# A change to a kernel

A Trainium2 kernel in raw Bass. Each change is traced through the code before it is run; then its result is given, and at the end why.

## The inputs

From the reference program:

~~~python
D_MODEL = 2048
BATCH = 1
SEQ = 256
DEPTH = 1
ATTN_HEAD_DIM = 64
D_ATTN = D_MODEL // 2
N_ATTN_HEADS = D_ATTN // ATTN_HEAD_DIM
ROT_DIM = ATTN_HEAD_DIM // 4
ROPE_THETA = 500000.0
DILATED_PATTERNS = ((128, 1), (512, 4), (2048, 16))
ATTN_BLOCK = 128
SSM_HEAD_DIM = 64
D_SSM = D_MODEL // 2
N_SSM_HEADS = D_SSM // SSM_HEAD_DIM
SSM_GROUPS = 4
SSM_STATE = 128
CONV_WIDTH = 4
SSD_CHUNK = 128
D_CONV = D_SSM + 2 * SSM_GROUPS * SSM_STATE
DT_MIN = 1e-3
DT_MAX = 1e-1
D_MIX = D_ATTN + D_SSM
D_IN = 3 * D_ATTN + D_SSM + D_CONV + N_SSM_HEADS
N_MEM = 256
N_CROSS_HEADS = 4
CROSS_HEAD_DIM = 128
D_CROSS = N_CROSS_HEADS * CROSS_HEAD_DIM
D_FF = 4 * D_MODEL
EPS = 1e-6
D_RNN = D_MODEL
RNN_BLOCKS = 16
RNN_BLOCK = D_RNN // RNN_BLOCKS
RNN_CONV = 4
LRU_C = 8.0
HEAD_DIM = 128
N_HEADS = D_MODEL // HEAD_DIM
N_KV_HEADS = 4
GROUP = N_HEADS // N_KV_HEADS
IDX_HEADS = 16
IDX_DIM = 64
TOPK_MAX = 256
Q_BLOCK = 128
ROPE_FRAC = 4
FFN_CONV = 3
LN_EPS = 1e-5
D_IN_2 = sum(SPLITS)
def setup_inputs(seed=0):
    out = dict(first_inputs(seed))
    for name, value in second_inputs(seed + 1).items():
        if name != "x":
            out[name + "_2"] = value
    return out
def setup_inputs(seed=0):
    import zlib
    import numpy as np
    out = dict(_drawn_inputs(seed))
    spreads = {}
    factors = {'g_cross': 6.183, 'g_mem': 4.419, 'g_cq': 4.916, 'g_ck': 6.498}
    for name, (base, spread) in spreads.items():
        noise = np.random.default_rng([zlib.crc32(name.encode()), seed]).standard_normal(out[name].shape)
        drawn = base * np.exp(spread * noise) if base else spread * noise
        out[name] = jnp.asarray(drawn.astype(out[name].dtype))
    for name, factor in factors.items():
        out[name] = (out[name] * factor).astype(out[name].dtype)
    return out
~~~

## The kernel

This version passes the check below. Parts that the changes do not touch are left out, as marked.

~~~python
from contextlib import ExitStack
import numpy as np
import concourse.bass as bass
from concourse import mybir
F32 = mybir.dt.float32
F32R = mybir.dt.float32r
I32 = mybir.dt.int32
ALU = mybir.AluOpType
ACT = mybir.ActivationFunctionType
AX_X = mybir.AxisListType.X
RAW = 5
RING = 4
# ... lines 13 to 62 left out
ROUNDS = [(0, 4), (4, 4), (8, 3)]
# ... lines 64 to 71 left out
    for job, c in (("z", 0), ("z", 1), ("q", 0), ("k", 0), ("v", 0), ("q", 1), ("k", 1), ("v", 1)):
# ... lines 73 to 77 left out
    for job in ("w_ck", "w_cq", "w_cv"):
# ... lines 79 to 91 left out
    for job, n in (("q2", 4), ("xr", 4), ("gr", 4), ("rnn", 4), ("att", 4), ("w_out2", 4)):
# ... lines 93 to 112 left out
class Bufs:
    def __init__(self, n, slots, wait):
        self.n, self.wait, self.load, self.booked, self.of, self.over = n, wait, [0] * slots, [], {}, {}
    def span(self, take, give):
        return range(take, max(give + self.wait, take + 1))
    def book(self, key, take, give, step, count):
        for t in self.span(take, give):
            self.load[t] += 1
            assert self.load[t] <= self.n, key
        self.booked.append((take, give, key, step, count))
    def settle(self):
        until, by = [0] * self.n, [None] * self.n
        for take, give, key, step, count in sorted(self.booked, key=lambda b: b[0]):
# ... lines 126 to 129 left out
class Plan:
    def __init__(self):
        self.grans = granules()
        self.at, self.slot, self.first, self.last = {}, [], {}, {}
        t = 0
        for g, (job, c, k, n) in enumerate(self.grans):
# ... lines 136 to 154 left out
        self.T, self.P, self.B = Bufs(NT, self.slots, 1), Bufs(NP, self.slots, 1), Bufs(NB, self.slots, 0)
    def end(self, job, c=0):
        return self.slot[self.last[job, c]]
    def count(self, job, c=0):
        return self.last[job, c] + 1
    def put(self, step, unit, slot):
        assert self.latest.get(step, 0) <= slot < self.slots, (step, unit, slot)
        self.latest[step] = slot
        self.count_of[step] = self.nth[step, unit] = self.count_of.get(step, 0) + 1
        self.due.setdefault(step, {}).setdefault(slot, []).append(unit)
    def chain(self, t, unit, steps, *bufs, apart=()):
        off = [0]
        for one, two in zip(steps, steps[1:]):
            off.append(off[-1] + (two not in ON_PE or one in ON_PE or two in apart))
# ... lines 169 to 174 left out
        for pool, key, a, i in at:
            pool.book(key, t + a, t + off[i], steps[i], self.count_of[steps[i]])
# ... lines 177 to 185 left out
    def __call__(self, step, slot):
        return self.due.get(step, {}).get(slot, ())
def norm_steps(P, n, sq):
    acc, add = None, 0
    for u, t in enumerate(sq):
# ... lines 191 to 197 left out
        else:
            was, add = add, max(t, add) + 1
            P.put(f"norm_add{n}", u, add)
            P.T.book(("norm", n, u), t, add, f"norm_add{n}", u)
            for s in range(was + 1, add + 1):
                P.T.load[s] += 1
    P.put(f"norm_add{n}", len(sq), add + 1)
    steps = ("norm_sum", "norm_rs") if n in (2, 3) else ("norm_sum", "norm_rs", "norm_spread", "norm_row")
    end = P.chain(add + 2, n, steps, (P.B, ("norm", n), "norm_sum", steps[-1]))
    for s in range(acc, add + 1):
        P.T.load[s] -= 1
    P.T.book(("norm", n, 0), acc, [t for t, x in P.due["norm_sum"].items() if n in x][0], "norm_sum", n + 1)
# ... lines 210 to 212 left out
def head_steps(P, u, t):
# ... lines 214 to 218 left out
    for H in heads(u):
        bufs += [(P.P, ("sm", H), "sm_max", "sm_tr"), (P.T, ("sm", H), "sm_copy", "sm_av"),
                 (P.B, ("sm_qk", H), "sm_qk", "sm_exp" if cross else "sm_max"),
                 (P.B, ("sm_tr", H), "sm_tr", "sm_copy"),
                 (P.B, ("sm_av", H), "sm_av", "co_l" if cross else "sm_out")]
    return P.chain(t, u, steps, *bufs, apart=("sm_tr",) if 4 <= u < 8 else ())
def ln_steps(P):
    e = [P.end("w_out2", c) for c in range(4)]
# ... lines 227 to 239 stand in the diff
            P.T.book(("ln_sq", u), sq[u], acc, "ln_acc", u)
            if u == 1:
# ... lines 242 to 247 stand in the diff
    P.T.book(("ln_sq", 0), sq[0], s1, "ln_s1", 1)
    for u in (6, 7):
        P.T.book(("ln_sq", u), sq[u], late, "ln_s2", 1)
    for i, step in enumerate(("ln_s2", "ln_stat", "ln_rows")):
        P.put(step, 0, late + i)
    P.B.book(("ln_s",), s1, late + 10, "ln_yw", 6)
    P.B.book(("ln_mean2",), late + 2, late + 5, "ln_meanrow", 1)
    for u in range(8):
# ... lines 256 to 261 left out
        if pool:
            P.T.book(("ln_y", u), take, t, "ln_hi", 2 * u + 2)
        else:
            P.put("ln_fin", u, t + 5)
            P.T.book(("ln_y", u), take, t + 5, "ln_fin", P.count_of["ln_fin"])
def res_steps(P):
    for u in range(16, 24):
        c, t = u // 2, u % 2
        end = P.end("w_down2", c)
# ... lines 271 to 281 left out
def make_plan():
    P = Plan()
    E, T, B = P.end, P.T, P.B
# ... lines 285 to 288 left out
    for u in range(8):
        P.put("norm_sq0", u, 1 + u // 2)
        add = 7 + u // 3
        if u:
            P.put("norm_add0", u, add)
            T.book(("norm", 0, u), 1 + u // 2, add, "norm_add0", u)
    P.put("norm_add0", 8, add)
    rs = P.chain(add + 1, 0, ("norm_sum", "norm_rs", "norm_spread", "norm_row"), (B, ("norm", 0), "norm_sum", "norm_row"))
    T.book(("norm", 0, 0), 1, [t for t, x in P.due["norm_sum"].items() if 0 in x][0], "norm_sum", 1)
# ... lines 298 to 301 left out
    acs = P.chain(E("dt") + 1, 0, ("dt_copy", "dt_rows", "dt_x", "dt_exp", "dt_one", "dt_ln", "dt_end", "dt_sums",
                                   "dt_acs"),
                  (T, ("dt",), "dt_copy", "dt_rows"), (B, ("dt_rows",), "dt_rows", "dt_x"),
                  (B, ("dt_sums",), "dt_sums", "dt_acs"))
# ... lines 306 to 312 left out
    for j in range(8):
        t = E("qkqk"[j // 2], j // 4) + 1 + 2 * (j % 2)
        rope.append(P.chain(t, j, ("qk_sq", "qk_sum", "qk_rs", "qk_gain", "qk_tr", "qk_copy"),
                            (T, ("qk", j), "qk_sq", "qk_tr"), (B, ("qk", j), "qk_tr", "qk_copy"), apart=("qk_tr",)))
# ... lines 317 to 334 left out
    out, sq = [], []
# ... lines 336 to 344 left out
    sq = []
# ... lines 346 to 364 left out
    sq = []
# ... lines 366 to 426 left out
        P.chain(max([s for s, x in P.due["at_mul"].items() if u in x][0], P.slot[P.first["att", 3] + u]) + 1, u,
                ("mg_hi", "mg_lo"))
# ... lines 429 to 442 left out
class Signals:
    def __init__(self, nc, ctx, plan):
        self.nc, self.ctx, self.plan, self.sems = nc, ctx, plan, {}
    def __getitem__(self, step):
        while step in SHARED:
            step = SHARED[step]
        if step not in self.sems:
            self.sems[step] = self.ctx.enter_context(self.nc.semaphore("s_" + step))
# ... lines 451 to 460 left out
    def wait_ge(self, sem, value):
        if self.seen.get(sem.name, 0) < value:
            self.seen[sem.name] = value
            self.e.wait_ge(sem, value)
# ... lines 465 to 481 left out
def program(nc, A):
    CL, CN = cst_layout()
    VL, VN = col_layout()
    P = make_plan()
    ctx = ExitStack()
    with ctx:
# ... lines 488 to 496 left out
        xT = xg[:, 16:].rearrange("p (f t) -> p f t", f=16)
# ... lines 498 to 562 left out
        def pair(x, u):
            return flat(x[:, 2 * u:2 * u + 2, :])
        def bank(job, c, b):
            return ps[2 * (P.chunks.index((job, c)) % 2) + b]
        def T(*key):
            return Ts[P.T.of[key]]
        def S(*key):
            return ps[4 + P.B.of[key]]
        def Pt(*key):
            return Ps[P.P.of[key]]
        def free_T(on, *key):
            if P.T.over[key]:
                on.wait_ge(*s(*P.T.over[key]))
# ... lines 576 to 578 left out
        def free_S(on, *key):
            if P.B.over[key]:
                on.wait_ge(*s(*P.B.over[key]))
        def root(i):
            return small[:, 16 * i:16 * i + 16]
        def weights(g):
# ... lines 585 to 590 left out
            name, chunk, first = {
# ... lines 592 to 598 left out
            if job == "w_down":
                c, first = c % 4, 8 * (c // 4)
            if job == "w_down2":
                c, first = c % 4, 2 * ROUNDS[c // 4][0]
            return A[name][chunk + c, first + k].rearrange("p k n -> p (k n)"), GRAN
        last_round = P.first["w_down2", 8]
        def slot(x, g):
# ... lines 606 to 668 left out
        def sync(e):
# ... lines 670 to 676 left out
            e.dma_start(xT[:, 2:4, :], x_in[:, 2:4, :]).then_inc(s["x1"], 16)
# ... lines 678 to 680 left out
            for f in range(4, 16, 2):
                e.dma_start(xT[:, f:f + 2, :], x_in[:, f:f + 2, :]).then_inc(s[f"x{f // 2}"], 16)
# ... lines 683 to 688 left out
            for t in range(P.slots):
# ... lines 690 to 713 left out
                if t == P.slot[P.first["w_gate2", 4]]:
# ... lines 715 to 720 left out
        def tensor(e):
            on = Waits(e)
            halved = P.last["w_out2", 3]
# ... lines 724 to 730 left out
            def token_sums(out, c, src, n, start):
                for i in range(n):
                    for k in range(2):
                        m = mm(out[:, c + k:c + k + 1], src[:, i * 256 + k * 128:i * 256 + k * 128 + 128],
                               C("ones")[:, 0:1], start=(start and i == 0 and k == 0))
                return m
            def pair_over(job, c):
# ... lines 738 to 747 left out
                elif job == "w_out_s":
                    on.wait_ge(*s("adds", 2 * c + 2))
# ... lines 750 to 769 left out
                elif job == "xr":
                    on.wait_ge(*s("xr_taps", 2 * c + 2))
                elif job == "gr":
                    on.wait_ge(*s("gr_gelu", 2 * c + 2))
                elif job == "rnn":
                    on.wait_ge(*s("rn_tanh", 2 * c + 2))
# ... lines 776 to 782 stand in the diff
                    on.wait_ge(*s("mu_taps", 2 * c + 2))
                elif c < 8:
                    on.wait_ge(*s("add3", 2 * c + 2))
                else:
                    on.wait_ge(*s("res_copy", P.nth["res_copy", 2 * c + 1]))
            def operand(job, c, k):
# ... lines 789 to 806 left out
                elif job == "w_out2" and c == 0:
                    on.wait_ge(*s("mg_lo", k + 1))
                elif job == "w_down2" and c % 4 == 0:
                    on.wait_ge(*s("mu_lo", 2 * ROUNDS[c // 4][0] + k + 1))
            def first_gran():
                out = (bank("xbc", 0, 0), bank("xbc", 0, 1))
                for i in range(2):
                    on.wait_ge(*s("x_lo", i + 1))
                    for h in range(2):
                        on.wait_ge(*part_done("lo", i, h))
                        for j in (2 * h, 2 * h + 1):
                            to = out[h][:, (j % 2) * 256:(j % 2) * 256 + 256]
                            for p, (w, o) in enumerate(((WH, XH), (WH, XL), (WL, XH))):
                                m = mm(to, tiles(slot(w, 0))[j][:, i, :], o[:, i, :], i == 0 and j % 2 == 0 and p == 0)
                m.then_inc(s["gemm"], 1)
            def residual(c, out):
                on.wait_ge(*s("add3", 10 + 2 * c))
                for t in range(2):
                    for i in range(4):
                        e.matmul(out[t][:, 128 * i:128 * i + 128], xT[:, 4 * c + i, 128 * t:128 * t + 128], C("ident"),
                                 start=i == 0, stop=True, is_transpose=True, skip_group_check=True)
            def gran(g):
                job, c, k, n = P.grans[g]
                q = P.chunks.index((job, c))
                if k == 0 and q >= 2:
                    pair_over(*P.chunks[q - 2])
                operand(job, c, k)
# ... lines 834 to 839 stand in the diff
                if job == "w_down2":
                    oh, ol = AH4, AL4
                if job == "w_out_s":
                    oh, ol = MH, ML
                passes = ((h, oh), (h, ol), (l, oh))
                out = (bank(job, c, 0), bank(job, c, 1))
# ... lines 846 to 855 left out
                elif job in MOVING:
                    for t in range(2):
                        to = out[t][:, :]
                        for i in range(2):
                            kt = (2 * k + i + 8) % 16 if job == "w_cq" else 2 * k + i
                            for p, (w, o) in enumerate(passes):
                                m = mm(to, o[:, kt, t * 128:t * 128 + 128], w[:, 512 * i:512 * i + 512],
                                       k == 0 and i == 0 and p == 0)
                elif job == "w_down2" and c >= 8:
# ... lines 865 to 867 left out
                    if g >= end - 4:
# ... lines 869 to 871 left out
                        todo = [(d // 2, n, slot(WH, n), slot(WL, n)) for n in (end - 4 + 2 * (d % 2), end - 3 + 2 * (d % 2))]
# ... lines 873 to 878 left out
                    if g >= end - 4:
                        if d == 1:
                            m.then_inc(s["ln_half"], 1)
                        elif d > 1:
                            m.then_inc(s["gemm"], 2)
                        return
                elif g == halved or g + 1 == halved:
                    last = g == halved
                    if not last:
# ... lines 888 to 898 stand in the diff
                        m.then_inc(s["ln_half"], 1)
                    return
                elif g == 1 or job == "w_gate2" and c == 0:
                    for i in range(2):
                        if g == 1:
                            on.wait_ge(*s("x_lo", i + 3))
                            on.wait_ge(*second_done("lo", i))
                        else:
                            on.wait_ge(*s("ln_lo", 2 * k + i + 1))
                        for j in range(4):
                            to = out[j // 2][:, (j % 2) * 256:(j % 2) * 256 + 256]
                            for p, (w, o) in enumerate(passes):
                                m = mm(to, tiles(w)[j][:, i, :], o[:, 2 * k + i, :],
                                       k == 0 and j % 2 == 0 and i == 0 and p == 0)
# ... lines 913 to 922 stand in the diff
                free_S(on, "norm", n)
                token_sums(S("norm", n), 0, T("norm", n, 0), 1, True).then_inc(s["norm_sum"], 1)
            def norm_spread(n):
                on.wait_ge(*s("norm_rs", n + 1))
                for k in range(2):
                    m = spread(S("norm", n)[:, 128 * k:128 * k + 128], rcol[:, 2 * n + k:2 * n + k + 1])
                m.then_inc(s["norm_spread"], 1)
            def dt_rows(_):
                on.wait_ge(*s("dt_copy", 1))
                free_S(on, "dt_rows")
# ... lines 933 to 935 left out
            def dt_sums(_):
                out, dta = S("dt_sums"), dts[:, 4, :]
                on.wait_ge(*s("dt_end", 1))
                free_S(on, "dt_sums")
# ... lines 940 to 942 left out
            def xs_pe(g):
                out = S("xs", g)
                on.wait_ge(*s("xbc_silu", g + 1))
                free_S(on, "xs", g)
# ... lines 947 to 951 left out
            def cb_pe(g):
                out = S("cb", g)
                on.wait_ge(*s("xbc_silu", 7 + g // 2))
                free_S(on, "cb", g)
                mm(out[:, 0:256], xbc[:, 8 + g, 0:128], xbc[:, 12 + g, :])
                mm(out[:, 256:384], xbc[:, 8 + g, 128:256], xbc[:, 12 + g, 128:256]).then_inc(s["cb_pe"], 1)
            def ssd_spread(u):
                out, acs = S("ssd_spread", u), dts[:, 5, :]
                on.wait_ge(*s("dt_acs", 1))
                free_S(on, "ssd_spread", u)
# ... lines 962 to 966 left out
            def ssd_y(u):
# ... lines 968 to 970 left out
                for h in two_heads:
                    free_S(on, "ssd_y", h)
# ... lines 973 to 977 left out
            def ssm_sum(g):
                on.wait_ge(*s("ssm_sq", g + 1))
                free_S(on, "ssm", g)
                token_sums(S("ssm", g), 0, T("ssm", g), 2, True).then_inc(s["ssm_sum"], 1)
# ... lines 982 to 986 left out
            def qk_tr(j):
                out, y = S("qk", j), T("qk", j)
                on.wait_ge(*s("qk_gain", j + 1))
                free_S(on, "qk", j)
# ... lines 991 to 1019 left out
            def sm_av(u):
# ... lines 1021 to 1027 left out
                for H in heads(u):
                    free_S(on, "sm_av", H)
# ... lines 1030 to 1035 left out
            def hn_tr(u):
                on.wait_ge(*s("hn_gain", u + 1))
                for t in range(2):
                    out, y = S("hn", u, t), T("hn", u, t)
                    free_S(on, "hn", u, t)
# ... lines 1041 to 1043 left out
            def kw_pe(_):
                kw, out, to = T("kw"), S("kw_dup"), S("kw_tr")
                on.wait_ge(*s("kw_copy", 1))
                free_S(on, "kw_dup")
                mm(out[:, 0:256], C("dup")[0:64, :], kw[0:64, 0:256])
                free_S(on, "kw_tr")
                for t in range(2):
                    m = tr(to[:, 80 * t:80 * t + 80], kw[0:80, t * 128:t * 128 + 128], 80)
                m.then_inc(s["kw_pe"], 1)
            def ix_qk(u):
# ... lines 1054 to 1056 left out
                for h in two_heads:
                    free_S(on, "ix", h)
# ... lines 1059 to 1064 left out
            def lru_pe(u):
                for n in (2 * u, 2 * u + 1):
# ... lines 1067 to 1069 left out
                    free_S(on, "lru", n)
                    mm(out[:, 0:256], lw[:, n % 4, 0, :], xr[:, n, :])
                    mm(out[:, 256:512], lw[:, n % 4, 1, :], xr[:, n, :]).then_inc(s["lru_pe"], 1)
            def ln_mean(_):
                on.wait_ge(*s("add2", 2))
                free_S(on, "ln_mean")
                token_sums(S("ln_mean"), 0, flat(xT[:, 0:4, :]), 4, True).then_inc(s["ln_mean"], 1)
# ... lines 1077 to 1080 left out
                m.then_inc(s["ln_mrow"], 1)
            def ln_s1(_):
                out = S("ln_s")
                on.wait_ge(*s("ln_acc", 6))
                free_S(on, "ln_s")
                token_sums(out, 0, T("ln_x"), 1, True)
# ... lines 1087 to 1099 stand in the diff
                    mm(out[:, 0:256], C("ones"), cst[:, a:a + 256])
            def ln_rows(_):
                on.wait_ge(*s("ln_stat", 1))
                for n, c in enumerate((8, 9, 10, 11)):
                    m = spread(S("ln_s")[:, 128 * n:128 * n + 128], stat[:, c:c + 1])
                m.then_inc(s["ln_rows"], 1)
                free_S(on, "ln_mean2")
# ... lines 1107 to 1165 left out
        def scalar(e):
            on = Waits(e)
            own = Tick(s["act"])
            def fn(out, x, func, **kw):
                return e.activation(out, x, func, **kw)
            def high(g):
                on.wait_ge(s[f"raw{g % RAW}"], 16 * (g // RAW + 1))
                if g >= RING:
                    on.wait_ge(s["gemm"], g - RING + 1)
# ... lines 1175 to 1177 left out
            def first_hi():
                for i in range(2):
                    on.wait_ge(s["x0" if i else "x0_first"], 16)
                    gain_high(XH, i, xT, "g_mix", i).then_inc(s["x_hi"], 1)
# ... lines 1182 to 1185 left out
            def second_hi():
                on.wait_ge(s["x1"], 16)
                for i in range(2):
                    gain_high(XH, 2 + i, xT, "g_mix", 2 + i).then_inc(s["x_hi"], 1)
                    on.wait_ge(s["raw1" if i else "raw1_first"], 16)
                    fn(second_half(slot(WH, 1), i), second_raw(i), ACT.Copy).then_inc(second_done("hi", i)[0], 1)
            def x_hi(f):
                on.wait_ge(s[f"x{f // 2}"], 16)
                for n in (f, f + 1):
                    gain_high(XH, n, xT, "g_mix", n).then_inc(s["x_hi"], 1)
            def norm_sq(n, u):
# ... lines 1197 to 1210 left out
                fn(T("norm", n, u)[:, :], pair(x, u), ACT.Square).then_inc(s[f"norm_sq{n}"], 1)
# ... lines 1212 to 1223 left out
            def xbc_tanh(u):
                on.wait_ge(*s("xbc_taps", u + 1))
                fn(T("xbc", u)[:, :], pair(xbc, u), ACT.Tanh).then_inc(s["xbc_tanh"], 1)
            def dt_copy(_):
                free_T(on, "dt")
                on.wait_ge(s["gemm"], P.count("dt"))
                fn(T("dt")[0:16, 0:256], bank("dt", 0, 0)[0:16, 0:256], ACT.Copy).then_inc(s["dt_copy"], 1)
# ... lines 1231 to 1237 left out
            def z_tanh(u):
                free_T(on, "z", u)
                on.wait_ge(*s("z_scale", u + 1))
                fn(T("z", u)[:, :], pair(zT, u), ACT.Tanh, scale=0.5).then_inc(s["z_tanh"], 1)
# ... lines 1242 to 1255 left out
            def ssm_sq(g):
                free_T(on, "ssm", g)
                on.wait_ge(*s("ssd_out", 2 * g + 2))
                fn(T("ssm", g)[:, :], pair(zT, g), ACT.Square).then_inc(s["ssm_sq"], 1)
# ... lines 1260 to 1268 left out
            def qk_sq(j):
                _, x, _ = qk_of(j)
                free_T(on, "qk", j)
                on.wait_ge(s["gemm"], P.count("qk"[j // 2 % 2], j // 4))
                fn(T("qk", j)[:, :], x[:, :], ACT.Square).then_inc(s["qk_sq"], 1)
# ... lines 1274 to 1278 left out
            def v_copy(u):
                c, t = u // 2, u % 2
                on.wait_ge(s["gemm"], P.count("v", c))
# ... lines 1282 to 1301 left out
            def sm_out(u):
                on.wait_ge(*s("sm_av", u + 1))
                if 8 <= u < 12:
                    on.wait_ge(s["gemm"], P.count("w_cv"))
# ... lines 1306 to 1308 left out
            def ma_hi(u):
                on.wait_ge(s["gemm"], P.count("v", 1))
# ... lines 1311 to 1313 left out
            def ca_hi(u):
                on.wait_ge(s["gemm"], P.count("v", 1) if u < 4 else P.count("w_out_a", 3))
                on.wait_ge(*s("adda", u + 1))
                gain_high(XH, (2 * u + 8) % 16, xT, "g_cross", 2 * u)
                gain_high(XH, (2 * u + 9) % 16, xT, "g_cross", 2 * u + 1).then_inc(s["ca_hi"], 1)
            def mem_hi(u):
                on.wait_ge(*s("ma_lo", 4))
                on.wait_ge(s["gemm"], P.count("w_out_s", 3))
                gain_high(AH2, 2 * u, memT, "g_mem", 2 * u)
                gain_high(AH2, 2 * u + 1, memT, "g_mem", 2 * u + 1).then_inc(s["mem_hi"], 1)
            def hn_sq(u):
                job = ("w_ck", "w_cq")[u]
                on.wait_ge(s["gemm"], P.count(job))
# ... lines 1327 to 1337 left out
            def cv_copy(t):
                on.wait_ge(*s("norm_rs", 3))
                on.wait_ge(s["gemm"], P.count("w_cv"))
                fn(cv[:, t, :], bank("w_cv", 0, t)[:, :], ACT.Copy, scale=rcol[:, 4 + t:5 + t]).then_inc(s["cv_copy"], 1)
            def ml_hi(u):
                on.wait_ge(*s("addc", u + 1))
                gain_high(XH, 2 * u, xT, "g_mlp", 2 * u)
                gain_high(XH, 2 * u + 1, xT, "g_mlp", 2 * u + 1).then_inc(s["ml_hi"], 1)
            def up_relu(u):
                free_T(on, "up", u)
                on.wait_ge(s["gemm"], P.count("w_up", u // 2))
                fn(T("up", u)[:, :], bank("w_up", u // 2, u % 2)[:, :], ACT.Relu).then_inc(s["up_relu"], 1)
            def up_hi(u):
                f = 2 * (u % 8)
                on.wait_ge(s["gemm"], P.count("w_co", 3) if u < 8 else P.count("w_down", 4 * (u // 8) - 1))
                on.wait_ge(*s("up_sq", u + 1))
                fn(AH2[:, f:f + 2, :], two(T("up", u)), ACT.Copy).then_inc(s["up_hi"], 1)
            def x3_hi(u):
                on.wait_ge(s["gemm"], P.count("w_up", 15))
                on.wait_ge(*s("dn", 25 + u))
                fn(XH[:, 2 * u:2 * u + 2, :], xT[:, 2 * u:2 * u + 2, :], ACT.Copy).then_inc(s["x3_hi"], 1)
# ... lines 1359 to 1364 left out
            def qi_copy(u):
                on.wait_ge(s["gemm"], P.count("qi", u // 2))
                fn(pair(qi, u), bank("qi", u // 2, u % 2)[:, :], ACT.Copy).then_inc(s["qi_copy"], 1)
            def kw_copy(_):
                free_T(on, "kw")
                on.wait_ge(s["gemm"], P.count("kiwi"))
                fn(T("kw")[0:80, 0:256], bank("kiwi", 0, 0)[0:80, 0:256], ACT.Copy).then_inc(s["kw_copy"], 1)
# ... lines 1372 to 1375 left out
            def ix_relu(u):
                on.wait_ge(*s("ix_qk", u + 1))
                for h in (2 * u, 2 * u + 1):
                    free_T(on, "ix", h)
                    m = fn(T("ix", h)[:, 0:384], S("ix", h)[:, 0:384], ACT.Relu, scale=0.125)
                m.then_inc(s["ix_relu"], 1)
            def v2_copy(t):
                on.wait_ge(s["gemm"], P.count("v2"))
                fn(v2[:, t, :], bank("v2", 0, t)[:, :], ACT.Copy).then_inc(s["v2_copy"], 1)
            def xr_tap(u):
                b = bank("xr", u // 2, u % 2)
                on.wait_ge(s["gemm"], P.count("xr", u // 2))
# ... lines 1388 to 1392 left out
            def lru_tanh(u):
                for n in (2 * u, 2 * u + 1):
                    y, x = T("lru_g", n), S("lru", n)
                    free_T(on, "lru_g", n)
# ... lines 1397 to 1416 left out
            def gr_sq(u):
                free_T(on, "gr", u)
                on.wait_ge(s["gemm"], P.count("gr", u // 2))
                fn(T("gr", u)[:, :], bank("gr", u // 2, u % 2)[:, :], ACT.Square).then_inc(s["gr_sq"], 1)
            def gr_tanh(u):
                b = T("gr", u)
                on.wait_ge(*s("gr_poly", u + 1))
                fn(b[:, :], b[:, :], ACT.Tanh, scale=float(np.sqrt(2.0 / np.pi))).then_inc(s["gr_tanh"], 1)
            def rn_tanh(u):
                free_T(on, "rn", u)
                on.wait_ge(s["gemm"], P.count("rnn", u // 2))
                fn(T("rn", u)[:, :], bank("rnn", u // 2, u % 2)[:, :], ACT.Tanh, scale=0.5).then_inc(s["rn_tanh"], 1)
            def at_tanh(u):
                free_T(on, "at", u)
                on.wait_ge(s["gemm"], P.count("att", u // 2))
                fn(T("at", u)[:, :], bank("att", u // 2, u % 2)[:, :], ACT.Tanh, scale=0.5).then_inc(s["at_tanh"], 1)
            def mg_hi(u):
                on.wait_ge(s["gemm"], P.first["att", 3] + u + 1)
                on.wait_ge(*s("at_mul", u + 1))
                fn(XH[:, 2 * u:2 * u + 2, :], xr[:, 2 * u:2 * u + 2, :], ACT.Copy, scale=0.5).then_inc(s["mg_hi"], 1)
            def ln_shiftrow(_):
# ... lines 1438 to 1446 stand in the diff
                fn(rb[:, 3, :], S("ln_mean2")[:, 0:256], ACT.Copy).then_inc(s["ln_meanrow"], 1)
            def ln_hi(u):
                y = T("ln_y", u)
                on.wait_ge(s["gemm"], P.count("w_out2", 3))
                if u == 0:
                    ln_meanrow()
                if u in ON_POOL:
                    on.wait_ge(*s("ln_sub", P.nth["ln_yw", u]))
                    for n in range(2):
                        f = 2 * u + n
                        m = fn(xT[:, f, :], y[:, 256 * n:256 * n + 256], ACT.Identity, scale=V("ln1_g", f),
# ... lines 1458 to 1460 left out
                    fn(XH[:, 2 * u:2 * u + 2, :], xT[:, 2 * u:2 * u + 2, :], ACT.Copy).then_inc(s["ln_hi"], 2)
# ... lines 1462 to 1466 left out
            def ln_fin(u):
                y = T("ln_y", u)
                on.wait_ge(*s("ln_lo", 2 * u + 2))
                for n in range(2):
                    f = 2 * u + n
                    on.wait_ge(*s("ln_y", 2 * P.nth["ln_y", u] + n - 1))
                    m = fn(xT[:, f, :], y[:, 256 * n:256 * n + 256], ACT.Identity, bias=V("ln1_b", f))
                m.then_inc(s["ln_fin"], 1)
            def res_copy(u):
                c = u // 2
                on.wait_ge(s["gemm"], P.count("w_down2", c))
                fn(res_part(u % 2, c - 8), bank("w_down2", c, u % 2)[:, :], ACT.Copy).then_inc(s["res_copy"], 1)
# ... lines 1479 to 1482 left out
            def gt_tap(u):
                x, y = bank("w_gate2", u // 2, u % 2), T("gt", u)
                free_T(on, "gt", u)
                on.wait_ge(s["gemm"], P.count("w_gate2", u // 2))
# ... lines 1487 to 1491 left out
            def gt_tanh(u):
                free_T(on, "gt_tanh", u)
                on.wait_ge(*s("gt_taps", u + 1))
                fn(T("gt_tanh", u)[:, :], T("gt", u)[:, :], ACT.Tanh).then_inc(s["gt_tanh"], 1)
            def mu_tap(u):
                x, y = bank("w_lin2", u // 2, u % 2), T("mu", u)
                free_T(on, "mu", u)
                on.wait_ge(s["gemm"], P.count("w_lin2", u // 2))
# ... lines 1500 to 1504 left out
            def mu_hi(u):
                r = u // 8
                f = 2 * (u - 2 * ROUNDS[r][0])
                if r:
                    on.wait_ge(s["gemm"], P.count("w_down2", 4 * r - 1))
# ... lines 1510 to 1512 left out
            e.dma_start(xT[:, 1, :], x_in[:, 1, :]).then_inc(s["x0"], 16)
# ... lines 1514 to 1639 left out
        def gpsimd(e):
# ... lines 1641 to 1654 left out
            def ln_acc(u):
# ... lines 1656 to 1662 left out
                on.wait_ge(*s("ln_sq", u + 1))
# ... lines 1664 to 1666 left out
                add(q[:, :], q[:, :], T("ln_sq", u)[:, :]).then_inc(s["ln_acc"], 1)
# ... lines 1668 to 1690 left out
        def vector(e):
            on = Waits(e)
            own = Tick(s["dve"])
            def tt(out, a, b, op):
                return e.tensor_tensor(out, a, b, op)
# ... lines 1696 to 1708 left out
            def first_lo():
                for i in range(2):
                    on.wait_ge(s["x_hi"], i + 1)
                    gain_low(XH, XL, i, xT, "g_mix", i).then_inc(s["x_lo"], 1)
# ... lines 1713 to 1716 left out
            def second_lo():
                for i in range(2):
                    on.wait_ge(s["x_hi"], i + 3)
                    gain_low(XH, XL, 2 + i, xT, "g_mix", 2 + i).then_inc(s["x_lo"], 1)
# ... lines 1721 to 1723 left out
            def x_lo(f):
                for n in (f, f + 1):
                    on.wait_ge(s["x_hi"], n + 1)
                    gain_low(XH, XL, n, xT, "g_mix", n).then_inc(s["x_lo"], 1)
# ... lines 1728 to 1796 left out
            def xbc_scale(u):
                free_T(on, "xbc", u)
                on.wait_ge(*s("norm_row", 1))
                on.wait_ge(s["gemm"], P.count("xbc", u // 2))
                tt(two(T("xbc", u)), two(bank("xbc", u // 2, u % 2)), twice(rb[:, 0, :]), ALU.mult).then_inc(s["xbc_scale"], 1)
# ... lines 1802 to 1805 left out
            def xbc_silu(u):
                on.wait_ge(*s("xbc_tanh", u + 1))
                stt(pair(xbc, u), T("xbc", u)[:, :], 1.0, pair(xbc, u), ALU.add, ALU.mult).then_inc(s["xbc_silu"], 1)
# ... lines 1809 to 1861 left out
            def z_scale(u):
                on.wait_ge(s["gemm"], P.count("z", u // 2))
                tt(zT[:, 2 * u:2 * u + 2, :], two(bank("z", u // 2, u % 2)), twice(rb[:, 0, :]), ALU.mult).then_inc(
                    s["z_scale"], 1)
            def z_silu(u):
                on.wait_ge(*s("z_tanh", u + 1))
                stt(pair(zT, u), T("z", u)[:, :], 1.0, pair(zT, u), ALU.add, ALU.mult).then_inc(s["z_silu"], 1)
# ... lines 1869 to 2009 left out
            def adds(u):
                on.wait_ge(s["gemm"], P.count("w_out_s", u // 2))
                tt(pair(xT, u), pair(xT, u), bank("w_out_s", u // 2, u % 2)[:, :], ALU.add).then_inc(s["adds"], 1)
# ... lines 2013 to 2016 left out
            def adda(u):
                free_T(on, "adda", u)
                on.wait_ge(*s("norm_row", 2))
                on.wait_ge(s["gemm"], P.count("w_out_a", u // 2))
                add_scaled(u, T("adda", u), bank("w_out_a", u // 2, u % 2), rb[:, 1, :]).then_inc(s["adda"], 1)
            def ca_lo(u):
                on.wait_ge(*s("ca_hi", u + 1))
                gain_low(XH, XL, (2 * u + 8) % 16, xT, "g_cross", 2 * u)
                gain_low(XH, XL, (2 * u + 9) % 16, xT, "g_cross", 2 * u + 1).then_inc(s["ca_lo"], 1)
# ... lines 2026 to 2049 left out
            def addc(u):
                on.wait_ge(s["gemm"], P.count("w_co", u // 2))
                tt(pair(xT, u), pair(xT, u), bank("w_co", u // 2, u % 2)[:, :], ALU.add).then_inc(s["addc"], 1)
            def ml_lo(u):
                on.wait_ge(*s("ml_hi", u + 1))
                gain_low(XH, XL, 2 * u, xT, "g_mlp", 2 * u)
                gain_low(XH, XL, 2 * u + 1, xT, "g_mlp", 2 * u + 1).then_inc(s["ml_lo"], 1)
            def up_sq(u):
                b = T("up", u)
                on.wait_ge(*s("up_relu", u + 1))
                stt(b[:, :], bank("w_up", u // 2, u % 2)[:, :], 0.0, b[:, :], ALU.max, ALU.mult).then_inc(s["up_sq"], 1)
# ... lines 2061 to 2063 left out
            def dn(u):
                free_T(on, "dn", u)
                on.wait_ge(*s("norm_row", 3))
                on.wait_ge(s["gemm"], P.count("w_down", u // 2))
                add_scaled(u % 8, T("dn", u), bank("w_down", u // 2, u % 2), rb[:, 0, :]).then_inc(s["dn"], 1)
            def x3_lo(u):
                on.wait_ge(*s("x3_hi", u + 1))
                pair_low(XH, XL, 2 * u, xT[:, 2 * u:2 * u + 2, :]).then_inc(s["x3_lo"], 1)
# ... lines 2072 to 2146 left out
            def rq(u):
                x, p, job, c = (k2, u, "k2", 0) if u < 2 else (q2, u - 2, "q2", u // 2 - 1)
                y, b, to = two(bank(job, c, u % 2)), two(T("rq", u)), x[:, 2 * p:2 * p + 2, :]
                free_T(on, "rq", u)
                on.wait_ge(s["tab"], 16)
                on.wait_ge(s["gemm"], P.count(job, c))
                for o, i in ((slice(0, 32), slice(32, 64)), (slice(32, 64), slice(0, 32))):
                    tt(b[o, :, :], y[i, :, :], tab[i, 1, :].unsqueeze(1).to_broadcast([32, 2, 256]), ALU.mult)
                tt(to, y, twice(tab[:, 0, :]), ALU.mult).then_inc(*own.up())
                on.wait_ge(*own.now)
                tt(to[0:64, :, :], to[0:64, :, :], b[0:64, :, :], ALU.add).then_inc(s["rq"], 1)
            def xr_taps(u):
                on.wait_ge(*s("xr_tap", u + 1))
                taps = [[V("rnn_w", w * 16 + 2 * u + k) for w in range(4)] for k in range(2)]
                later_taps(halves_of(bank("xr", u // 2, u % 2)), [xr[:, 2 * u + k, :] for k in range(2)],
                           taps).then_inc(s["xr_taps"], 1)
            def lru_la(u):
                on.wait_ge(*s("lru_tanh", u + 1))
                on.wait_ge(*s("lam_end", 1))
                for n in (2 * u, 2 * u + 1):
                    g, y = T("lru_g", n), T("lru_y", n)
                    free_T(on, "lru_y", n)
# ... lines 2169 to 2187 left out
            def gr_poly(u):
                b = T("gr", u)[:, :]
# ... lines 2190 to 2192 left out
                tt(b, b, bank("gr", u // 2, u % 2)[:, :], ALU.mult).then_inc(s["gr_poly"], 1)
            def gr_gelu(u):
                b = T("gr", u)[:, :]
                on.wait_ge(*s("gr_tanh", u + 1))
                stt(b, b, 1.0, bank("gr", u // 2, u % 2)[:, :], ALU.add, ALU.mult).then_inc(s["gr_gelu"], 1)
            def gr_mul(u):
                on.wait_ge(*s("gr_gelu", u + 1))
                on.wait_ge(*s("lru_scan", u + 1))
                stt(pair(xr, u), T("gr", u)[:, :], 0.5, pair(xr, u), ALU.mult, ALU.mult).then_inc(s["gr_mul"], 1)
            def rn_mul(u):
                on.wait_ge(*s("rn_tanh", u + 1))
                on.wait_ge(*s("gr_mul", u + 1))
                stt(pair(xr, u), T("rn", u)[:, :], 1.0, pair(xr, u), ALU.add, ALU.mult).then_inc(s["rn_mul"], 1)
            def at_mul(u):
# ... lines 2207 to 2209 left out
                stt(b, b, 1.0, pair(q2, u), ALU.add, ALU.mult).then_inc(*own.up())
                on.wait_ge(*own.now)
                on.wait_ge(*s("rn_mul", u + 1))
                tt(pair(xr, u), b, pair(xr, u), ALU.add).then_inc(s["at_mul"], 1)
# ... lines 2214 to 2220 left out
            def ln_shift(u):
                x = xT[:, 2 * u:2 * u + 2, :]
                on.wait_ge(*s("ln_shiftrow", 1))
                if u < 2:
                    m = tt(x, x, twice(rb[:, 2, :]), ALU.subtract)
                else:
# ... lines 2227 to 2232 stand in the diff
                else:
                    on.wait_ge(s["gemm"], P.count("w_out2", u // 2))
                if u < 2:
                    m = stt(x, x, ALPHA, b, ALU.mult, ALU.add)
                else:
                    on.wait_ge(*s("ln_shift", u + 1))
                    m = tt(x, x, b, ALU.add)
                m.then_inc(s["add2"], 1)
            def ln_stat(_):
                x = S("ln_s")
# ... lines 2243 to 2253 left out
            def ln_y(u):
                rows, y = S("ln_s"), halves_of(T("ln_y", u))
                free_T(on, "ln_y", u)
                on.wait_ge(*s("ln_rows", 1))
                done = []
                for n in range(2):
                    f = 2 * u + n
                    stt(y[n], xT[:, f, :], V("ln1_g", f), rows[:, 0:256], ALU.mult, ALU.mult).then_inc(*own.up())
# ... lines 2262 to 2266 left out
            def ln_yw(u):
                free_T(on, "ln_y", u)
                on.wait_ge(*s("ln_rows", 1))
                tt(two(T("ln_y", u)), xT[:, 2 * u:2 * u + 2, :], twice(S("ln_s")[:, 0:256]),
                   ALU.mult).then_inc(s["ln_yw"], 1)
            def ln_lo(u):
                y = halves_of(T("ln_y", u))
                if u in ON_POOL:
                    on.wait_ge(*s("ln_hi", 2 * u + 2))
                    pair_low(XH, XL, 2 * u, xT[:, 2 * u:2 * u + 2, :]).then_inc(s["ln_lo"], 2)
# ... lines 2277 to 2282 left out
            def gt_taps(u):
                on.wait_ge(*s("gt_tap", u + 1))
                taps = [[V("ffn_wg", w * 44 + 2 * u + k) for w in range(3)] for k in range(2)]
                later_taps(halves_of(bank("w_gate2", u // 2, u % 2)), halves_of(T("gt", u)), taps).then_inc(s["gt_taps"], 1)
# ... lines 2287 to 2290 left out
            def mu_taps(u):
                on.wait_ge(*s("mu_tap", u + 1))
                taps = [[V("ffn_wu", w * 44 + 2 * u + k) for w in range(3)] for k in range(2)]
                later_taps(halves_of(bank("w_lin2", u // 2, u % 2)), halves_of(T("mu", u)), taps).then_inc(s["mu_taps"], 1)
# ... lines 2295 to 2302 left out
            def add3(u):
                x, b = pair(xT, u % 8), bank("w_down2", u // 2, u % 2)[:, :]
                on.wait_ge(s["gemm"], P.count("w_down2", u // 2))
# ... lines 2306 to 2312 left out
                    m = tt(x, x, b, ALU.add)
                m.then_inc(s["add3"], 1)
            def res_bn(u):
                c, t = u // 2, u % 2
                if c < 11:
                    x = res_part(t, c - 8)
# ... lines 2319 to 2325 stand in the diff
                on.wait_ge(*s("res_bn", 7 + t))
                e.bn_aggr(both, parts[:, t, :]).then_inc(*own.up())
                on.wait_ge(*own.now)
                ts(res_col(0, t), both[:, 0:1], 1.0, None, ALU.mult).then_inc(*own.up())
                ts(v, both[:, 1:2], LN_EPS, None, ALU.add).then_inc(*own.up())
                root_of(rs, v, q).then_inc(*own.up())
                on.wait_ge(*own.now)
                stt(res_col(4, t), res_col(0, t), -1.0, rs, ALU.mult, ALU.mult).then_inc(s["res_stat"], 1)
            def res_y(t, c):
# ... lines 2335 to 2337 left out
                stt(x, bank("w_down2", 11, t)[:, :] if c == 3 else x, res_col(0, t), res_row(0, c), ALU.subtract, ALU.mult).then_inc(*own.up())
# ... lines 2339 to 2346 left out
            for t in range(P.slots):
# ... lines 2348 to 2361 left out
                for u in P("ln_shift", t):
                    ln_shift(u)
# ... lines 2364 to 2383 left out
                for u in P("add2", t):
                    add2(u)
# ... lines 2386 to 2519 left out
    def put(name, v):
        a, w = CL[name]
        c[:, a:a + w] = v
# ... lines 2523 to 2564 left out
    I = {k: np.asarray(v) for k, v in inputs.items()}
# ... lines 2566 to 2622 left out
~~~

## The check

Each version is built for the chip and then run in the instruction-level simulator with its race detector on. The run must end, and the outputs must be finite and agree with the reference within bounds. A version can fail by a data race, a semaphore race, a deadlock, NaN or inf, wrong values, a read of memory that it has not written, or a refusal by the build. The simulator fills memory that was never written with NaN and refuses most reads of bytes that still belong to an earlier tile. The race detector takes semaphore waits and drains, with what follows from them, as order. Queue order serves between TensorE's matmuls and transposes, except in the row-tile case below; on another engine it does not order a compute instruction's write after an earlier compute instruction's read, whatever the distance. It also counts as data races, when nothing orders them, two engines on one PSUM bank and 32-partition quadrant, reads included; two matmuls from different row tiles of one tiling mode into one bank and quadrant; and two Pool instructions in which different Q7 cores both read or both write the same 16 partitions, the cores being counted from each operand's start partition. A wait on an engine's compute instruction covers its earlier compute instructions. Most reads of SBUF or PSUM bytes last written under another tensor's name are refused, padding included.

## Change 1, to the kernel above

~~~diff
--- before.py
+++ after.py
@@ -227,13 +227,14 @@
     t = P.chain(e[0] + 3, 0, ("ln_mean", "ln_mu", "ln_mrow", "ln_shiftrow"),
                 (P.B, ("ln_mean",), "ln_mean", "ln_shiftrow"))
     shift = [t + 1 + u // 2 for u in range(8)]
-    adds = [max(e[u // 2] + (u != 6), shift[u] + 1 if u > 1 else 0) for u in range(8)]
+    adds = [max(e[u // 2] + (u < 6), shift[u] + 1 if u > 1 else 0) for u in range(8)]
     sq = [max(adds[u], shift[u]) + (u < 6) for u in range(8)]
     acc = sq[0] + 1
-    for u in range(8):
-        P.put("ln_shift", u, shift[u])
-        P.put("add2", u, adds[u])
-        P.put("ln_sq", u, sq[u])
+    for u in range(9):
+        if u < 8:
+            P.put("ln_shift", u, shift[u])
+        P.put("add2", u, adds[min(u, 7)])
+        P.put("ln_sq", u, sq[min(u, 7)])
         if 1 <= u < 6:
             acc = max(acc, sq[u]) + 1
             P.put("ln_acc", u, acc)
@@ -242,6 +243,7 @@
                 one = acc
     P.put("ln_acc", 6, acc + 1)
     s1 = max(acc + 3, e[3] - 1)
+    P.B.book(("ln_tile",), P.slot[P.first["w_out2", 3]], e[3] + 1, "add2", 9)
     late = max(s1 + 1, sq[7] + 1)
     P.put("ln_s1", 0, s1)
     P.T.book(("ln_x",), one, s1, "ln_s1", 1)
@@ -776,7 +778,7 @@
                 elif job == "att":
                     on.wait_ge(*s("at_tanh", 2 * c + 2))
                 elif job == "w_out2":
-                    on.wait_ge(*s("add2", 2 * c + 2))
+                    on.wait_ge(*s("add2", 2 * c + 2 + c // 3))
                 elif job == "w_gate2":
                     on.wait_ge(*s("gt_taps", 2 * c + 2))
                 elif job == "w_lin2":
@@ -834,6 +836,7 @@
                 if g > 1:
                     on.wait_ge(s["lo"], g + 1)
                 h, l = slot(WH, g), slot(WL, g)
+                apart = (job, c) == ("w_out2", 3)
                 oh, ol = XH, XL
                 if job in ("w_ck", "w_cv", "w_co", "w_down"):
                     oh, ol = AH2, AL2
@@ -888,11 +891,18 @@
                         on.wait_ge(s["lo"], g + 2)
                     for j in (2, 3) if last else (0, 1):
                         to = out[j // 2][:, (j % 2) * 256:(j % 2) * 256 + 256]
+                        if apart and j == 3:
+                            to = S("ln_tile")[:, 0:256]
                         for gr in (g - 1, g) if last else (g, g + 1):
                             kt, gh, gl = 2 * P.grans[gr][2], slot(WH, gr), slot(WL, gr)
                             for i in range(2):
                                 for w, o in ((gh, oh), (gh, ol), (gl, oh)):
                                     m = mm(to, tiles(w)[j][:, i, :], o[:, kt + i, :], False)
+                            if j == 3 and gr < g:
+                                ln_s2_squares()
+                        if j == 2:
+                            m.then_inc(s["ln_half"], 1)
+                            ln_s2_sums()
                     if last:
                         m.then_inc(s["gemm"], 2)
                     else:
@@ -913,10 +923,13 @@
                 else:
                     for j in range(4):
                         to = out[j // 2][:, (j % 2) * 256:(j % 2) * 256 + 256]
+                        if apart and j == 3:
+                            to = S("ln_tile")[:, 0:256]
+                            free_S(on, "ln_tile")
                         for i in range(2):
                             for p, (w, o) in enumerate(passes):
                                 m = mm(to, tiles(w)[j][:, i, :], o[:, 2 * k + i, :],
-                                       k == 0 and j % 2 == 0 and i == 0 and p == 0)
+                                       k == 0 and (j % 2 == 0 or apart and j == 3) and i == 0 and p == 0)
                 m.then_inc(s["gemm"], 1)
             def norm_sum(n):
                 on.wait_ge(*s(f"norm_add{n}", NORM_PAIRS[n]))
@@ -1087,13 +1100,19 @@
                 token_sums(out, 2, T("ln_sq", 0), 1, False).then_inc(s["ln_s1"], 1)
             def ln_s2(_):
                 out = S("ln_s")
-                for u in (6, 7):
+                for u in (7, 8):
                     on.wait_ge(*s("add2", u + 1))
-                    token_sums(out, 0, pair(xT, u), 2, False)
+                    token_sums(out, 0, xT[:, u + 7, :], 1, False)
                     on.wait_ge(*s("ln_sq", u + 1))
-                    m = token_sums(out, 2, T("ln_sq", u), 2, False)
+                    m = token_sums(out, 2, T("ln_sq", 7)[:, 256 * (u - 7):256 * (u - 7) + 256], 1, False)
                 m.then_inc(s["ln_s2"], 1)
                 keep_busy(4)
+            def ln_s2_sums():
+                on.wait_ge(*s("add2", 7))
+                token_sums(S("ln_s"), 0, pair(xT, 6), 2, False)
+            def ln_s2_squares():
+                on.wait_ge(*s("ln_sq", 7))
+                token_sums(S("ln_s"), 2, T("ln_sq", 6), 2, False)
             def keep_busy(n):
                 a, out = CL["ident"][0], bank("w_gate2", 0, 0)
                 for _ in range(n):
@@ -1438,9 +1457,14 @@
                 on.wait_ge(*s("ln_mrow", 1))
                 fn(rb[:, 2, :], S("ln_mean")[:, 0:256], ACT.Copy).then_inc(s["ln_shiftrow"], 1)
             def ln_sq(u):
-                free_T(on, "ln_sq", u)
                 on.wait_ge(*s("add2", u + 1))
-                on.wait_ge(*s("ln_shift", u + 1))
+                if u < 8:
+                    free_T(on, "ln_sq", u)
+                    on.wait_ge(*s("ln_shift", u + 1))
+                if u > 6:
+                    a = 256 * (u - 7)
+                    fn(T("ln_sq", 7)[:, a:a + 256], xT[:, u + 7, :], ACT.Square).then_inc(s["ln_sq"], 1)
+                    return
                 fn(T("ln_sq", u)[:, :], pair(xT, u), ACT.Square).then_inc(s["ln_sq"], 1)
             def ln_meanrow():
                 on.wait_ge(*s("ln_meanrow_pe", 1))
@@ -2227,6 +2251,12 @@
                     m = stt(x, x, ALPHA, twice(rb[:, 2, :]), ALU.mult, ALU.subtract)
                 m.then_inc(s["ln_shift"], 1)
             def add2(u):
+                if u > 6:
+                    x, b = xT[:, u + 7, :], (bank("w_out2", 3, 1) if u == 7 else S("ln_tile"))[:, 0:256]
+                    on.wait_ge(*((s["ln_half"], 2) if u == 7 else (s["gemm"], P.count("w_out2", 3))))
+                    on.wait_ge(*s("ln_shift", 8))
+                    tt(x, x, b, ALU.add).then_inc(s["add2"], 1)
+                    return
                 x, b = pair(xT, u), bank("w_out2", u // 2, u % 2)[:, :]
                 if u == 6:
                     on.wait_ge(s["ln_half"], 1)
@@ -2319,7 +2349,7 @@
                     on.wait_ge(*s("res_copy", P.nth["res_copy", u]))
                 else:
                     x = bank("w_down2", c, t)[:, :]
-                    on.wait_ge(*((s["gemm"], P.count("w_down2", c)) if t else (s["ln_half"], 2)))
+                    on.wait_ge(*((s["gemm"], P.count("w_down2", c)) if t else (s["ln_half"], 3)))
                 e.bn_stats(parts[:, t, 6 * (c - 8):6 * (c - 8) + 6], x).then_inc(s["res_bn"], 1)
             def res_stat(t):
                 both, v, rs, q = stat[:, 20:22], *(res_col(n, t) for n in (1, 2, 3))
~~~

### Trace

Step 1, inventory in diff order.
- `ln_steps`: `adds[7]` moves from `e[3]+1` to `e[3]`. A ninth `add2` and `ln_sq` unit are put in the slots of unit 7.
- A new PSUM booking `("ln_tile",)` runs from the first slot of `w_out2` chunk 3 to `e[3]+1`, released by `add2` 9.
- `pair_over`: the `w_out2` wait becomes `2*c + 2 + c//3`.
- `gran`: a flag `apart`. In the halved branch j=3 goes to `S("ln_tile")`, an `ln_half` increment follows j=2, and the calls `ln_s2_sums` and `ln_s2_squares` sit inside the granule.
- General branch: j=3 goes to `ln_tile`, with `free_S` and its own start flag.
- `ln_s2`: units 7 and 8 over xT 14 and 15. Two new helpers cover unit 6.
- `ln_sq`, `add2`: units 7 and 8 each take one 256-column half.
- `res_bn`: the `ln_half` wait goes from 2 to 3.

Step 2, slots. `w_out2` has eight granules per chunk (`mg_lo`, k+1, two k-tiles each). With one granule per slot, e1=e0+8, e2=e0+16, e3=e0+24. If the row chain ends at e0+5, shift[0]=e0+6, shift[6]=shift[7]=e0+9. adds = e0+1, e0+1, e0+9, e0+9, e0+17, e0+17, e0+24, e0+24. sq[0]=e0+7 and sq[5]=e0+18, sq[6]=sq[7]=e0+24. Running acc: 8, 9, 11, 12, 19, 20. `ln_acc` 6 lies at e0+21, and s1=max(e0+23, e0+23)=e3-1. late=e3+1, one slot earlier than before. The lists stay nondecreasing, so `put`'s assertion holds for units 7 and 8 in one slot. The loop's ninth trip skips `ln_shift` and the `1 <= u < 6` block.

Step 3, is the ln_s bank opened before the in-granule sums? `ln_s1` starts it with `token_sums(out, 0, T("ln_x"), 1, True)` in slot e3-1. The last granule runs in slot e3, so the starting matmul precedes on the same PE queue. The Trainium skill's PSUM page says matmuls start and complete in program order and that a matmul without first_mm adds where the bit is set. Columns 0 to 3 were written by `ln_s1`, so the False-start sums add. The slot distance rests on one granule per slot, which the printed lines suggest but do not show.

Step 4, coverage of sums. `ln_s2_sums` adds pair(xT,6), which is tiles 12 and 13, into columns 0 and 1 with n=2. `ln_s2` adds xT[u+7]: 14 and 15, n=1 each. Squares: T("ln_sq",6) whole in the granule, then T("ln_sq",7)[0:256] and [256:512]. Nothing is counted twice and nothing is dropped.

Step 5, the product itself. Chunk 3, k=0: j=0 starts bank 0, j=2 starts bank 1, and j=3 starts `ln_tile` through `apart and j == 3`. Trips k=1 to 5 accumulate. At k=6 (`g+1 == halved`), j=0,1 take both granules and `ln_half` becomes 1. At k=7, j=2 takes granules g-1 and g to bank 1, `ln_half` 2. Then j=3 takes both to `ln_tile`, and `gemm` rises by 2. Each j receives all eight granules. The `m` of j=2 is the last matmul of that tile because the helpers return no `m` into it, and `m` after j=3 is the last weight matmul.

Step 6, could the open j=3 group be broken by the sums between its granules? The sums go to `S("ln_s")`, the group to `S("ln_tile")`. Both are booked at e3 (span of `ln_tile` to e3 with wait 0, `ln_s` from e3-1), so they hold different banks. No first_mm touches either in between.

Step 7, readers of the banks. `add2` 6 reads bank 0 after `ln_half` 1, while PE writes bank 1 and `ln_s`. `add2` 7 reads bank 1 columns 0:256 after `ln_half` 2, while PE writes only `ln_s` and `ln_tile`. `add2` 8 reads `ln_tile` after `gemm` reaches the full count. No two engines share a bank. Columns 256:512 of bank 1 are left unwritten in this chunk, and the only printed reader, `add2` 7, stops at 256. The operands are one SBUF and one PSUM tensor, legal for VectorE.

Step 8, does the PE granule waiting on other engines make a cycle? Last granule, after j=2: wait `add2` 7. DVE's `add2(6)` waits `ln_half` 1, given in slot e3-1, and then `ln_shift`. That closes. Then `ln_s2_squares` waits `ln_sq` 7; ACT's `ln_sq(6)` waits `add2` 7 and a free T slot. `add2(8)` waits for the end of the granule but stands behind `add2(6)` on DVE, and `ln_sq(8)` behind `ln_sq(6)` on ACT.

Step 9, the remaining arm: `high(g)` waits `gemm >= g - 3`. During the last granule `gemm` stands at halved-1, since k=6 gave none. `high(halved+2)` needs halved-1 and passes; `high(halved+3)` needs halved and would block until the granule ends. If ACT issued `high(halved+3)` before `ln_sq(6)`, or DVE its low part before `add2(6)`, a deadlock would follow. The slot loops of both engines are left out. `first_hi` and `second_hi` cover granules 0 and 1 apart, which leaves open what slot e3 would issue. This stays an open risk, not a finding.

Step 10, semaphore totals. `ln_half`: 1, 2 from `w_out2`, then `d == 1` of the final chunk gives 3, and `res_bn` waits 3. All increments come from PE in order, so each value has one source. `add2` totals 9: chunks 0 to 2 wait 2, 4, 6 and chunk 3 waits 9. `ln_s2` waits 8 and 9, and `ln_rows`, hence `ln_y` and `ln_yw`, follow it.

Step 11, SBUF order. `add2(7)` and `add2(8)` write xT 14 and 15 after `ln_shift` 8, with an explicit wait. `ln_sq` 7 and 8 write disjoint halves of one T tile; `free_T` is called at 7. `ln_s2` waits `ln_sq` 8 and 9 before reading them, and the tile is booked to late.

Step 12, reuse of the `ln_tile` bank. `free_S(on, "ln_tile")` precedes the first j=3 write, at k=0. A next holder would wait on `add2` 9, after the last read. Load: `ln_mean` has ended near e0+5, and `ln_s` plus `ln_tile` make two of the four banks ps[4] to ps[7] among the printed bookings. `keep_busy` writes the w_gate2 bank 0 pair, last used by chunk 2 and read by `add2` 5 and 6 in count, long done.

Step 13, weighing. No printed line yields a race, a missing write or a wrong sum. The riskiest new access is the PE wait inside the last granule on `ln_sq` 7. It is closed by `add2(6)` needing only `ln_half` 1 and `ln_shift`, provided neither `high(halved+3)` nor its low part is issued earlier in slot e3. The forecast is a pass, with deadlock as the main alternative.

Verdict before the run: it passes the check (chance of passing: 77 in 100).

### Result

The version passed the check.

## Why change 1 passed

A near version failed with a data race:

~~~text
PsumBankConflict: PSUM bank conflict (core 0): DVE READ(ps1) and the earlier PE WRITE(ps1) both use PSUM bank 1, partitions 0-31, and nothing orders them: the earlier instruction is PE instruction #15016 and engine DVE is only synchronized with PE instructions through #15006.
Prior Instruction I-18894 :  PE Matmult out=[dt.float32@ps1_set+256:[[512, 128], [1, 256]]] in=[dt.float32r@XH_set+3328:[[4096, 128], [1, 256]], dt.float32r@WL_set+2112:[[4480, 128], [1, 128]]] start_tensor_calc=False stop_tensor_calc=True tile_size=(128, 128) tile_position=(0, 0) 
[cut]
~~~

From that version to this one:

~~~diff
--- before.py
+++ after.py
@@ -244,4 +244,5 @@
     P.put("ln_acc", 6, acc + 1)
     s1 = max(acc + 3, e[3] - 1)
+    P.B.book(("ln_tile",), P.slot[P.first["w_out2", 3]], e[3] + 1, "add2", 9)
     late = max(s1 + 1, sq[7] + 1)
     P.put("ln_s1", 0, s1)
@@ -836,4 +837,5 @@
                     on.wait_ge(s["lo"], g + 1)
                 h, l = slot(WH, g), slot(WL, g)
+                apart = (job, c) == ("w_out2", 3)
                 oh, ol = XH, XL
                 if job in ("w_ck", "w_cv", "w_co", "w_down"):
@@ -890,4 +892,6 @@
                     for j in (2, 3) if last else (0, 1):
                         to = out[j // 2][:, (j % 2) * 256:(j % 2) * 256 + 256]
+                        if apart and j == 3:
+                            to = S("ln_tile")[:, 0:256]
                         for gr in (g - 1, g) if last else (g, g + 1):
                             kt, gh, gl = 2 * P.grans[gr][2], slot(WH, gr), slot(WL, gr)
@@ -920,8 +924,11 @@
                     for j in range(4):
                         to = out[j // 2][:, (j % 2) * 256:(j % 2) * 256 + 256]
+                        if apart and j == 3:
+                            to = S("ln_tile")[:, 0:256]
+                            free_S(on, "ln_tile")
                         for i in range(2):
                             for p, (w, o) in enumerate(passes):
                                 m = mm(to, tiles(w)[j][:, i, :], o[:, 2 * k + i, :],
-                                       k == 0 and j % 2 == 0 and i == 0 and p == 0)
+                                       k == 0 and (j % 2 == 0 or apart and j == 3) and i == 0 and p == 0)
                 m.then_inc(s["gemm"], 1)
             def norm_sum(n):
@@ -2246,5 +2253,5 @@
             def add2(u):
                 if u > 6:
-                    x, b = xT[:, u + 7, :], bank("w_out2", 3, 1)[:, 256 * (u - 7):256 * (u - 7) + 256]
+                    x, b = xT[:, u + 7, :], (bank("w_out2", 3, 1) if u == 7 else S("ln_tile"))[:, 0:256]
                     on.wait_ge(*((s["ln_half"], 2) if u == 7 else (s["gemm"], P.count("w_out2", 3))))
                     on.wait_ge(*s("ln_shift", 8))
~~~

The easiest place to break is the read of tile 14 while PE is still finishing chunk 3. After j=2, `m.then_inc(s["ln_half"], 1)` raises the semaphore to 2, and `add2` unit 7 reads `bank("w_out2", 3, 1)` while the j=3 matmuls of the same granule are still to come. Here `to = S("ln_tile")[:, 0:256]` sends j=3 to another bank, and unit 8 reads that bank only after the full `gemm` count.

The near version kept j=3 in columns 256:512 of bank 1. Its message names a write at `ps1_set+256`, PE instruction #15016, and a DVE read of ps1 ordered only through #15006. The operand `XH_set+3328` is k-tile 13 and `WL_set` is the third pass, so this is the sixth j=3 matmul. Four token-sum matmuls plus six make the gap of ten, if only matmuls are counted. The reader's instruction is cut; it is likely `add2` unit 7.

The message and the PSUM skill page give the same rule: two engines may not use one bank and quadrant together, even at disjoint columns. On the chip the near version would likely collide (not run).

The new bank is opened by its own start at k=0, booked to `e[3] + 1`, and released by `add2` 9.

The trace in hindsight. Step 7 decided it: it lists which banks PE writes during the reads of `add2` 6 and 7, and the near version's message confirms that hazard. Step 5 supplies the start flag and accumulation. 

Steps 2 and 3 rest on one granule per slot. Step 9 rests on the left-out slot loops ("an open risk, not a finding"), and step 12 on unprinted bookings and chunk order. The pass shows that no deadlock through `high` occurs in this build and that the bank bookings fit. It does not show what slot e3 issues, which step 9 left open.

To carry over. When a change lets an engine read part of a PSUM result before the granule ends, check that every matmul issued after the signal, in that granule or a later one, writes another bank (or quadrant), not merely other columns, or first waits for that read, and that a new bank has its own start matmul (or, on trn2, a memset to 0 and no start on any matmul).
